# A change to a kernel

A Trainium2 kernel in raw Bass. Each change is traced through the code before it is run; then its result is given, and at the end why.

## The inputs

From the reference program:

~~~python
D_MODEL = 1024
BATCH = 1
SEQ = 256
DEPTH = 2
CHUNK = 64
N_A_LAYERS = DEPTH // 2
N_B_LAYERS = DEPTH - N_A_LAYERS
EPS = 1e-6
MA_HEADS = 8
MA_QK = 64
MA_V = D_MODEL // MA_HEADS
MA_CONV = 4
MA_QK_COLS = 2 * MA_HEADS * MA_QK
MA_PROJ = MA_QK_COLS + 2 * D_MODEL + 2 * MA_HEADS
SB_HEADS = 16
SB_DIM = D_MODEL // SB_HEADS
SB_BLOCK = 128
PEER_HEADS = 8
PEER_NKEYS = 128
PEER_EXPERTS = PEER_NKEYS * PEER_NKEYS
PEER_QDIM = 256
PEER_TOPK = 16
PEER_BLOCK = 128
PLE_DIM = 256
N_MIXERS = 2
D_FF = 2816
FFN_HALF = 0.5
MLA_HEADS = 16
MLA_Q_RANK = 512
MLA_KV_RANK = 256
MLA_NOPE = 64
MLA_ROPE = 32
MLA_V = 64
ROPE_THETA = 10000.0
FOX_HEADS = 16
FOX_HEAD_DIM = 64
Q_BLOCK = 128
N_MLA_LAYERS = (DEPTH + N_MIXERS - 1) // N_MIXERS
N_FOX_LAYERS = DEPTH // N_MIXERS
_drawn_inputs = setup_inputs
def setup_inputs(seed=0):
    out = dict(first_inputs(seed))
    for name, value in second_inputs(seed + 1).items():
        if name != "x":
            out[name + "_2"] = value
    return out
def setup_inputs(seed=0):
    import zlib
    import numpy as np
    out = dict(_drawn_inputs(seed))
    spreads = {}
    factors = {'ada_b': 3.315,
     'norm_mix_g': 6.409,
     'norm_ffn_g': 4.495,
     'ma_hnorm_g': 7.991,
     'kv_ada_b': 8.0,
     'kv_norm_g': 8.0,
     'k_norm_g': 8.0,
     'sb_q_norm_g': 8.0,
     'mla_g_q_lat_2': 3.612,
     'mla_g_qn_2': 3.76,
     'mla_g_kn_2': 3.477,
     'fox_g_qn_2': 3.949,
     'fox_g_kn_2': 3.056,
     'g_ple_2': 5.648}
    for name, (base, spread) in spreads.items():
        noise = np.random.default_rng([zlib.crc32(name.encode()), seed]).standard_normal(out[name].shape)
        drawn = base * np.exp(spread * noise) if base else spread * noise
        out[name] = __import__('jax').numpy.asarray(drawn.astype(out[name].dtype))
    for name, factor in factors.items():
        out[name] = (out[name] * factor).astype(out[name].dtype)
    return out
~~~

## The kernel

This version passes the check below. Parts that the changes do not touch are left out, as marked.

~~~python
import math
from contextlib import ExitStack
import numpy as np
import concourse.bass as bass
from concourse import mybir
F32 = mybir.dt.float32
F32R = mybir.dt.float32r
I32 = mybir.dt.int32
U32 = mybir.dt.uint32
ALU = mybir.AluOpType
ACT = mybir.ActivationFunctionType
AX = mybir.AxisListType
P = 128
S = 256
NT = S // P
D = 1024
KD = D // P
TW = 512
EPS = 1e-6
HUGE = 3.0e38
MASKED = 1.0e30
MH, MQK, MV = 8, 64, 128
SH, SD = 16, 64
PH, PK, PTOP = 8, 128, 16
PSLOTS = PH * PTOP
FF = 2816
FB = FF // P
AH = 16
MLA_Q, MLA_KV, NOPE, ROPE, AV = 512, 256, 64, 32, 64
MLA_D = NOPE + ROPE
FOX_D = 64
HG = 4
RING = 6
UNIT = 2 * TW
# ... lines 35 to 41 stand in the diff
    ctx = ExitStack()
    with ctx:
        def sb(name, shape, dt=F32):
            return ctx.enter_context(nc.sbuf_tensor("sb_" + name, shape, dt))
        def sem(name):
            return ctx.enter_context(nc.semaphore(name))
        X = sb("x", [P, NT, D])
        H = sb("h", [P, NT, D])
        xt_at = nc.sbuf_base
        XT = (sb("xT_hi", [P, KD, S], F32R), sb("xT_lo", [P, KD, S], F32R))
        XTF = nc.alloc_sbuf_tensor_at("sb_xT_whole", [P, 2 * KD * S], F32, offset=xt_at)
        MOD = sb("mod", [P, 6 * D])
        GAIN = sb("gain", [P, 2, D])
        w_at = nc.sbuf_base
        W = sb("w", [P, RING, UNIT])
# ... lines 57 to 61 left out
        KVMOD = sb("kvmod", [P, 2 * D])
# ... lines 63 to 67 left out
        after = sb("after", [P, P])
# ... lines 69 to 96 left out
        def part(start, *shape, of=None):
            n = int(np.prod(shape))
            assert start + n <= ARENA, (start, shape)
            v = (A if of is None else of)[:, start:start + n]
            if len(shape) == 2:
                v = v.rearrange("p (a b) -> p a b", b=shape[1])
            elif len(shape) == 3:
                v = v.rearrange("p (a b c) -> p a b c", b=shape[1], c=shape[2])
            elif len(shape) == 4:
                v = v.rearrange("p (a b c e) -> p a b c e", b=shape[1], c=shape[2], e=shape[3])
            return v
# ... lines 108 to 110 left out
        def modulation(c):
            if c < 24:
                at_ = c % 12 * TW
                return MOD[:, at_:at_ + TW], c % 12 in (2, 3, 8, 9)
            return KVMOD[:, (c - 24) * TW:(c - 23) * TW], c >= 26
# ... lines 116 to 127 left out
        def linear(name, kc, tiles, width, out, fetch=None, root=None, soft=False, x=XT, of=None):
            stage("linear", weights=name, kc=kc, tiles=tiles, width=width, out=out, fetch=fetch, root=root, soft=soft,
# ... lines 130 to 141 left out
        def model_prep(gain, soft=True, row=False):
            prep((lambda t: X[:, t, :], KD, gain, 0, 0), soft=soft, row=row)
        def model_norm(gain, shift=None, scale=None, ada=()):
            norm(lambda t: X[:, t, :], D, gain, shift, scale, ada=ada)
        def mod(i):
            return MOD[:, i * D:(i + 1) * D]
        def copy_to(dst, width=TW):
            return lambda t, j: ("copy", dst[:, t, j * width:(j + 1) * width])
        def residual(gate):
            return lambda t, j: ("residual", X[:, t, j * TW:(j + 1) * TW],
                                 None if gate is None else gate[:, j * TW:(j + 1) * TW])
        def ffn(name, gain, soft=True):
            model_prep(gain, soft=soft, row=True)
            stage("ffn", weights=name, soft=True)
# ... lines 156 to 158 left out
        m_o = part(6160, NT, D)
        m_h = part(8208, NT, D)
        stage("linearT", weights="ma_w_qk", tiles=2, dst=m_qk, soft=True)
        linear("ma_w_vo", KD, 4, TW, lambda t, j: ("copy by ACT", m_v[:, t, 4 * j:4 * j + 4, 0:MV]) if j < 2
               else ("sigmoid", m_o[:, t, (j - 2) * TW:(j - 1) * TW]))
        stage("gates", weights="ma_w_g", groups=2, m=MH, ada=(6, 7, 8))
# ... lines 165 to 170 left out
        stage("linearT", weights="peer_w_q0", tiles=4, dst=(part(0, 16, S, of=AR), part(4096, 16, S, of=AR)), soft=True)
        stage("subkeys", weights="sub_keys0", soft=True)
# ... lines 173 to 177 left out
        gains.append(("norm_ffn_g1", D))
        def embed(i):
            model_prep(f"g_ple{i}")
            e_g, e_p = part(0, NT, D), part(2048, NT, 256)
# ... lines 182 to 184 left out
            linear(f"ple_proj{i}", 2, 2, TW,
                   lambda t, j: ("residual", X[:, t, j * TW:(j + 1) * TW], e_g[:, t, j * TW:(j + 1) * TW]),
# ... lines 187 to 193 left out
        a_kn = MOD[:, 0:2 * D].rearrange("p (t n) -> p t n", t=NT)
        a_v = MOD[:, 2 * D:4 * D].rearrange("p (t n) -> p t n", t=NT)
# ... lines 196 to 200 left out
        stage("attend", qT=a_qT, kT=a_kT, dk=MLA_D, begun=1, soft=True,
              probs=[part(3 * TW * g, 3 * TW) for g in range(4)], probT=[KVMOD[:, 0:3 * TW], part(6144, 3 * TW)],
# ... lines 203 to 207 left out
        model_prep("g_mix_1", row=True)
        f_k = part(0, NT, D)
        f_q = part(2048, NT, AH, FOX_D + 1)
        f_v = part(4128, NT, D)
        f_qT, f_kT = part(6176, AH, S), part(10272, AH, S)
        stage("fox_in", soft=True, sources=[("fox_w_in", n) for n in range(8, 16)] + [("fox_w_in", n) for n in range(4)] +
              [("fox_w_g", 0)] + [("fox_w_in", n) for n in (*range(4, 8), *range(16, 24))])
        stage("attend", qT=f_qT, kT=f_kT, dk=FOX_D + 1, begun=2, soft=True,
              probs=[part(x, 3 * TW) for x in (0, 1536, 14368, 15904)], probT=[KVMOD[:, 0:3 * TW], MOD[:, D:D + 3 * TW]],
              v=lambda s, h: f_v[:, s, h * AV:(h + 1) * AV])
        linear("fox_w_o", KD, 2, TW, residual(None), soft=True)
        ffn("ffn2_1", "g_ffn2_1")
        embed(1)
        stage_done = sem("stage_done")
# ... lines 222 to 227 stand in the diff
        decay_moved = sem("decay_moved")
        stored = sem("stored")
        w_loaded = [sem(f"w_loaded{q}") for q in range(RING)]
        unit_used = sem("unit_used")
        hi_ready = sem("hi_ready")
        lo_ready = sem("lo_ready")
        names = ["bank_ready", "bank_free0", "bank_free1", "rms_ready", "h_ready", "sq_ready", "sum_ready", "scaled_ready",
                 "turned", "turned_taken0", "turned_taken1",
                 "gates_in", "log_in", "log_out", "scan_ready", "rowsT_ready", "rows_taken", "floor_ready",
                 "decay_spread", "exponent_ready", "exp_ready", "scores_ready", "scores_taken", "probs_ready", "pv_ready",
                 "pv_taken", "max_ready", "probsT_ready",
                 "probsT_taken0", "probsT_taken1", "conv_ready",
                 "hidden_gate", "hidden_silu", "hidden_raw",
                 "x_added", "chunk_turned", "chunk_hi", "chunk_lo", "root_ready", "rs_ready", "diag_ready", "rs_spread",
                 "row_ready", "gains_turned", "gates_scaled", "hidden_hi", "hidden_ready",
                 "cond_ready", "angles_ready", "sines_ready", "key_roots", "keys_ready", "roped", "decay_ready", "h_in_psum", "top_shifted", "top_exp", "picked",
# ... lines 244 to 250 left out
        SEM = {n: sem(n) for n in names}
        row_loaded = [sem(f"row_loaded{q}") for q in range(ROWS)]
# ... lines 253 to 319 left out
        for st in STAGES:
# ... lines 321 to 332 left out
        for st, after_ in zip(STAGES, STAGES[1:] + [{}]):
# ... lines 334 to 336 left out
        for n, st in enumerate(STAGES):
# ... lines 338 to 362 left out
        for st in STAGES[1:]:
            groups.append(groups[-1] + (not st.get("soft")))
        def at(st, name, n=0):
# ... lines 366 to 368 left out
        def loaded(r):
            return row_loaded[r % ROWS], 16 * (r // ROWS + 1)
# ... lines 371 to 410 left out
                        best=more(heads, PTOP), best_at=more(heads * PTOP).bitcast(U32),
                        row=more(heads * PTOP).bitcast(U32), col=more(heads * PTOP).bitcast(U32),
                        rowf=more(heads * PTOP), colf=more(heads * PTOP),
                        exp_row=more(heads * PTOP), exp_col=more(heads * PTOP), sums=more(heads))
        SCORE = part(12288, 16, PK)
        LATE_SCORE = PS[:, 4:8, :].rearrange("p a b -> p (a b)")
        PICK_FIRST = picking(0, SCORE, part(0, PH, PTOP * PTOP), part(4096, PH, PTOP, PTOP), A[:, 10240:12288])
        PICK_SECOND = picking(1, LATE_SCORE.rearrange("p (b c) -> p b c", c=PK),
                              LATE_SCORE.rearrange("p (b c) -> p b c", c=PTOP * PTOP),
                              LATE_SCORE.rearrange("p (h a b) -> p h a b", a=PTOP, b=PTOP), WHF[:, 2048:4096])
        def pick_half(t, half):
            both = PS[:, 5:7, :].rearrange("p a b -> p (a b)")
            return picking(t, w_score, both.rearrange("p (b c) -> p b c", c=PTOP * PTOP),
                           both.rearrange("p (h a b) -> p h a b", a=PTOP, b=PTOP), WHF[:, 4096:5120],
# ... lines 425 to 431 stand in the diff
        WEIGHTS = part(16896, NT, PSLOTS)
        EXPERTF = part(17152, NT, PSLOTS)
        LISTED = part(17408, NT, PSLOTS).bitcast(I32)
        w_kT = XTF[:, 0:2048].rearrange("p (a b) -> p a b", b=S)
        w_v = XTF[:, 2048:4096].rearrange("p (a b) -> p a b", b=D)
        w_xT = WHF[:, 0:1024].rearrange("p (a b) -> p a b", b=P)
        w_xqT = WHF[:, 4096:5120].rearrange("p (a b) -> p a b", b=P)
        w_k, w_q = WHF[:, 1024:2048], WHF[:, 2048:3072]
        w_k2, w_q2 = WHF[:, 3072:4096], WHF[:, 4096:5120]
        w_qT = WHF[:, 3072:4096].rearrange("p (a b) -> p a b", b=P)
        w_log, w_lost = WHF[:, 0:1024], WHF[:, 1024:2048]
        w_att = [WHF[:, 2048:3072], WHF[:, 4096:5120]]
        w_query = WHF[:, 1024:2048].rearrange("p (a b) -> p a b", b=TW)
        w_queryT = WHF[:, 2048:4096].rearrange("p (a b) -> p a b", b=P)
# ... lines 446 to 471 left out
        f_l, f_e, f_c = (MOD[0:16, n * S:(n + 1) * S] for n in range(3))
# ... lines 473 to 487 left out
        r_ang = small[:, 64:128]
        r_turn = small[:, 128:192]
        r_cs = small[:, 192:256]
# ... lines 491 to 493 left out
        q_squares = [x[:, 0:AH * MLA_D] for x in (KVMOD, MOD[:, 4 * D:6 * D])]
# ... lines 495 to 500 left out
        rope_loaded = sem("rope_loaded")
        gains_loaded = sem("gains_loaded")
# ... lines 503 to 505 left out
        def split_hi(act, st, q, turn=0):
# ... lines 507 to 514 left out
        def upper_part(act, st, q, turn=0):
# ... lines 516 to 519 left out
        def split_lo(dve, st, q, turn=0):
# ... lines 521 to 523 left out
        def lower_part(eng, e, st, q, turn=0):
# ... lines 525 to 530 left out
        def _(sp):
            def load(st, n, pos, turn):
                sp.wait_ge(unit_used, turn * RING + pos + 1)
                src = d[st["weights"]][n] if isinstance(n, int) else \
                    d[st["weights"]][bass.ds(n, 1)].rearrange("a p n -> (a p) n")
                sp.dma_start(W[:, pos % RING, 0:st["floats"]], src).then_inc(w_loaded[pos % RING], 16)
            for st in STAGES:
                units, pos = st["units"], st["unit0"]
                turns = units // RING if units >= 2 * RING and not st.get("sources") else 0
                if turns:
                    with sp.Fori(0, turns) as i:
                        for q in range(RING):
                            load(st, i * RING + q, pos + q, i)
                for q in range(turns * RING, units):
                    if st.get("sources"):
                        name, n = st["sources"][q]
                        sp.wait_ge(unit_used, pos + q + 1)
                        sp.dma_start(W[:, (pos + q) % RING, 0:st["floats"]], d[name][n]
                                     ).then_inc(w_loaded[(pos + q) % RING], 16)
                    else:
                        load(st, q, pos + q, 0)
                for n, (name, idx, floats) in enumerate(st.get("loads", ())):
                    sp.wait_ge(unit_used, pos + n + 1)
                    sp.dma_start(W[:, (pos + n) % RING, 0:floats], d[name][idx]
                                 ).then_inc(w_loaded[(pos + n) % RING], 16)
                for n, c in enumerate(st.get("ada", ())):
# ... lines 557 to 563 stand in the diff
                                     d["ada_w0"][4 * c + u] if c < 12 else d["ada_w1"][4 * (c - 12) + u]
                                     ).then_inc(w_loaded[pos % RING], 16)
            sp.wait_ge(stage_done, 4 * (groups[-1] + 1))
            sp.dma_start(d["out"], X[:, :, :]).then_inc(stored, 16)
            sp.wait_ge(stored, 16)
        @block.gpsimd
        def _(pool):
            pool.memset(ident[:, :], 0.0)
            pool.memset(ones[:, :], 1.0)
            pool.memset(never[:, :], 0.0)
            pool.memset(causal[:, :], 0.0)
            pool.memset(zrow[:, :].bitcast(F32), 0.0)
            pool.memset(warm[:, :].bitcast(F32), 1.0)
            pool.memset(groups_sum[:, :], 0.0)
            pool.memset(eps[:, :], EPS)
# ... lines 579 to 600 left out
            pool.drain().then_inc(consts_ready, 1)
            pool.memset(own_column[:, :, :], 0.0)
            pool.drain()
            pool.affine_select(out=own_column[:, :, :], in_=own_column[:, :, :], compare_op=ALU.not_equal, fill=1.0,
                               base=0, pattern=[[1, 32], [-1, 32]], channel_multiplier=0)
            pool.drain().then_inc(consts_ready, 1)
            def weave(st):
                def claim(name, count):
                    pool.wait_ge(SEM[name], count)
                    pool.sem_inc(SEM["claimed"], 1)
                for r in range(8 * PSLOTS):
                    w, n = r // PSLOTS, r % PSLOTS
                    layer, t, kind = window(w)
                    if kind == 0 and w and n in ((0,) if w == 2 else (0, PSLOTS // 2)):
                        claim("picked", at(st, "picked", {2: 1, 4: 2, 6: 4}[w] + (n > 0)))
                    if kind and n == 0:
                        claim("listed", w // 2 + 1)
# ... lines 618 to 625 stand in the diff
                pool.wait_ge(SEM["key_roots"], at(st, "key_roots", 1))
                for t in range(NT):
                    root = rs[:, t * AH:(t + 1) * AH].unsqueeze(2)
                    for lo, hi, x in source(t):
                        ins = pool.tensor_tensor(k(t)[:, :, lo:hi], x, root.to_broadcast([P, AH, hi - lo]), ALU.mult)
                ins.then_inc(SEM["keys_ready"], 1)
            def mla_in(st):
                keys_scaled(st, lambda t: a_k[:, t, :, :], lambda t: (
                    (0, NOPE, a_kn[:, t, :].rearrange("p (h e) -> p h e", e=NOPE)),
                    (NOPE, MLA_D, r_pe[:, t, :].unsqueeze(1).to_broadcast([P, AH, ROPE]))))
            def fox_in(st):
                k = lambda t: f_k[:, t, :].rearrange("p (h e) -> p h e", e=FOX_D)
                keys_scaled(st, k, lambda t: ((0, FOX_D, k(t)),))
            for st in STAGES:
# ... lines 640 to 662 left out
        def _(pe):
            mm, tr = nc.tensor.matmul, nc.tensor.transpose
            pe.wait_ge(consts_ready, 1)
# ... lines 666 to 968 left out
            def weave(st):
                def gather(w, k):
                    layer, t, kind = window(w)
                    if w == 0 and k == 4:
                        pe.wait_ge(gains_loaded, 16 * (len(column_gains) + 10))
                        for n, x in enumerate((mod(1), KVMOD[:, D:2 * D], mod(0), KVMOD[:, 0:D])):
# ... lines 975 to 977 left out
                        tr(PS[:, 3, 0:88], w_gains[0:88, :], ident[0:88, 0:88]).then_inc(SEM["gains_turned"], 1)
                    if kind == 0:
                        if k == 8:
                            pe.wait_ge(SEM["picked"], at(st, "picked", (0, 1, 3, 5)[w // 2]))
                            tr(PS[:, 2, 0:P], EXPERTF[:, t, :], ident[:, :]).then_inc(SEM["list_turned"], 1)
                        return
                    if k == 0:
                        pe.wait_ge(SEM["weights_ready"], w // 2 + 1)
                        tr(PS[:, 2, P:2 * P], WEIGHTS[:, t, :], ident[:, :]).then_inc(SEM["weights_turned"], 1)
                        if w // 2:
                            pe.wait_ge(SEM["mix_taken"], w // 2)
                    if k % 8 == 0:
                        pe.wait_ge(SEM["wide_ready"], 4 * (w // 2) + k // 8 + 1)
                    for g in range(TICK):
                        pe.wait_ge(*loaded(w * PSLOTS + TICK * k + g))
# ... lines 993 to 999 stand in the diff
                def chain(t):
                    turns, cols, units = 14 * t, 12 * t, st["unit0"] + len(st["loads"]) // NT * t
                    def turned(src, jobs=2):
                        nonlocal turns
                        for b in range(jobs):
                            if turns >= 2:
                                pe.wait_ge(SEM["tile_taken"], turns - 1)
                            for c in range(4):
                                ins = tr(PS[:, 3 + turns % 2, c * P:(c + 1) * P],
                                         src[:, (4 * b + c) * P:(4 * b + c + 1) * P], ident[:, :])
                            ins.then_inc(SEM["tile_turned"], 1)
                            turns += 1
                    def column(x=w_xT):
                        nonlocal cols, units
# ... lines 1014 to 1232 left out
        def _(act):
# ... lines 1234 to 1238 left out
                act.dma_start(GAIN[:, n % 2, 0:width], d[name].partition_broadcast(P)).then_inc(gain_loaded[n % 2], 16)
            act.dma_start(ccol[:, :], d["c"]).then_inc(cond_loaded, 16)
            for c0, c1, name in ((0, 12, "ada_b0"), (12, 24, "ada_b1"), (24, 28, "kv_ada_b")):
                for b in range(2):
                    act.dma_start(PARTIAL[SUMS + c0:SUMS + c1, b, :], d[name].rearrange("(c n) -> c n", n=TW)
                                  ).then_inc(bias_loaded, 16)
            load_gain(0)
            act.wait_ge(cond_loaded, 16)
            f(ccol[:, :], ccol[:, :], ACT.Silu).then_inc(SEM["cond_ready"], 1)
            act.dma_start(bias8[0:MH, :], d["ma_b_if"]).then_inc(inputs_loaded, 16)
            act.dma_start(bias16[:, :], d["fox_b_f"]).then_inc(inputs_loaded, 16)
            act.dma_start(m_cw, d["conv_w"]).then_inc(inputs_loaded, 16)
            act.dma_start(posi[:, :], d["positions"]).then_inc(rope_loaded, 16)
            for n, name in enumerate(("mla_g_qn", "mla_g_kn")):
# ... lines 1253 to 1260 stand in the diff
                if st.get("ahead"):
                    for q in range(st["ahead"]["split_before"]):
                        upper_part(act, st["ahead"], q)
            def prep(st):
                n = 0
                if st["woven"]:
                    act.wait_ge(SEM["picked"], at(st, "picked"))
                    ahead(st)
                for p in st["parts"]:
                    for c in range(p["chunks"]):
                        act.wait_ge(SEM["chunk_turned"], at(st, "chunk_turned", n + 1))
                        f(XT[0][:, p["xt"] + c, :], PS[:, st["bank0"] + n % 4, n // 4 * S:(n // 4 + 1) * S], ACT.Copy,
                          scale=gain_cols[:, p["gain"] + c:p["gain"] + c + 1]).then_inc(SEM["chunk_hi"], 1)
                        n += 1
# ... lines 1275 to 1287 left out
            def linear(st):
# ... lines 1289 to 1291 left out
                for q in range(per):
                    split_hi(act, st, q)
                for j in range(st["tiles"]):
                    for q in range((j + 1) * per, min((j + 2) * per, st["units"])):
                        split_hi(act, st, q)
                    if j == st["tiles"] - 1:
                        ahead(st)
                    if j == 0:
                        roots_spread(st, 0)
                        if st["root"] is not None:
                            act.wait_ge(SEM["rs_ready"], at(st, "rs_ready"))
                    for t in range(NT):
                        what, dst, *_ = st["out"](t, j)
                        if what in ("sigmoid", "copy by ACT") or (what == "copy" and t == 0):
                            if t == 0:
# ... lines 1307 to 1312 stand in the diff
                            func = ACT.Sigmoid if what == "sigmoid" else ACT.Copy
                            if st["root"] is None:
                                ins = f(dst, src, func)
                            else:
                                ins = f(dst, src, func, scale=tok_rs[:, 2 * st["root"] + t:2 * st["root"] + t + 1])
                            ins.then_inc(SEM[f"bank_free{t}"], 1)
                    if j == 0 and st["fetch"]:
                        act.wait_ge(SEM["side_turned"], at(st, "side_turned", 1))
                        f(st["fetch"][2][0], PS[:, 0, :].rearrange("p (a b) -> p a b", b=S), ACT.Copy
                          ).then_inc(SEM["side_hi"], 1)
            def linearT(st):
                parts_ = isinstance(st["dst"], tuple)
                for q in range(4):
                    split_hi(act, st, q)
                for j in range(st["tiles"]):
                    for q in range(4 * j + 4, min(4 * j + 8, st["units"])):
                        split_hi(act, st, q)
                    for b in range(0, 4, 1 if parts_ else 2):
                        n = 4 * j + b
                        if b == 3:
                            act.wait_ge(unit_used, used(st["unit0"] + 4 * j + 3))
                        else:
                            act.wait_ge(SEM["bank_ready"], at(st, "bank_ready", 3 * j + b + 1))
                        f((st["dst"][0] if parts_ else st["dst"])[:, n, :], PS[:, n % 8, 0:S], ACT.Copy
                          ).then_inc(SEM["turned_taken0"], 1)
            def log_sigmoid_in(m, pre, a, e):
                f(a[0:m, :], pre[0:m, :], ACT.Abs)
                act.drain()
                f(e[0:m, :], a[0:m, :], ACT.Exp, scale=-1.0)
# ... lines 1342 to 1348 stand in the diff
                f(g_i[0:MH, :], PS[0:MH, 0, 0:S], ACT.Identity, bias=bias8[0:MH, 0:1])
                f(g_f[0:MH, :], PS[0:MH, 1, 0:S], ACT.Identity, bias=bias8[0:MH, 1:2])
                act.drain().then_inc(SEM["gates_in"], 1)
                log_sigmoid_in(MH, g_f, g_t, g_e)
                modulations(st)
                act.wait_ge(SEM["rowsT_ready"], at(st, "rowsT_ready", 1))
                f(m_floor, PS[:, 3, 0:NT * MH].rearrange("p (a b) -> p a b", b=MH), ACT.Exp
                  ).then_inc(SEM["floor_ready"], 1)
            def taken(st, jobs):
                n = 0
                for _, chunks, width, dst in jobs:
                    for t in range(NT):
                        for c0 in range(0, chunks, 4):
                            if n % 2 == 0 or isinstance(dst, tuple):
                                c1 = min(c0 + 4, chunks)
                                act.wait_ge(SEM["turned"], at(st, "turned", n + 1))
                                f((dst[0] if isinstance(dst, tuple) else dst)[0:width, c0:c1, t * P:(t + 1) * P],
                                  PS[0:width, n % 8, 0:(c1 - c0) * P].rearrange("p (a b) -> p a b", b=P),
                                  ACT.Copy).then_inc(SEM["turned_taken0"], 1)
                            n += 1
            def split_ahead(st):
                if st["next"]:
                    for q in range(st["next"]["split_before"]):
                        upper_part(act, st["next"], q)
            def turn(st):
                split_ahead(st)
                taken(st, st["jobs"])
            def norm(st):
# ... lines 1377 to 1383 stand in the diff
                    act.drain()
                    f(rms[:, t:t + 1], ss[:, t:t + 1], ACT.Sqrt, scale=1.0 / w, bias=eps[:, 0:1]
                      ).then_inc(SEM["rms_ready"], 1)
                modulations(st)
                split_ahead(st)
                taken(st, [(None, w // P, P, XT)])
            def headnorm(st):
                if st["gain"] + 1 < len(gains):
                    load_gain(st["gain"] + 1)
                n, m = st["heads"] * st["hd"], NT * st["heads"]
                src = st["sides"][0][0]
                for t in range(NT):
                    f(H[:, t, 0:n], heads_of(src, t, n), ACT.Square).then_inc(SEM["sq_ready"], 1)
                act.wait_ge(SEM["sum_ready"], at(st, "sum_ready", NT))
# ... lines 1398 to 1453 left out
            def weave(st):
# ... lines 1455 to 1457 left out
                def gather(w, k):
                    layer, t, kind = window(w)
# ... lines 1460 to 1476 left out
                    if w == 0 and k == 4:
                        act.wait_ge(SEM["gains_turned"], 1)
# ... lines 1479 to 1502 left out
                def chain(t):
                    turns, cols, units = 14 * t, 12 * t, st["unit0"] + len(st["loads"]) // NT * t
                    def stats(n):
                        act.wait_ge(SEM["x_ready"], 2 * t + n + 1)
                        f(H[:, t, :], X[:, t, :], ACT.Square, accum_out=ss[:, ROOT:ROOT + 1])
                        act.drain()
                        f(rms[:, ROOT:ROOT + 1], ss[:, ROOT:ROOT + 1], ACT.Sqrt, scale=1.0 / D, bias=eps[:, 0:1]
# ... lines 1510 to 1634 left out
            def mla_in(st):
# ... lines 1636 to 1676 left out
                block_taken(st, 6, 0, a_v[:, 0, TW:D], 2)
            def fox_in(st):
# ... lines 1679 to 1686 left out
                block_taken(st, 1, 0, f_k[:, 0, TW:D], 0)
# ... lines 1688 to 1714 left out
                block_taken(st, 5, 0, f_v[:, 0, TW:D], 0)
# ... lines 1716 to 1768 left out
            for st in STAGES:
# ... lines 1770 to 1772 left out
                if st["kind"] in ("weave", "ffn", "mlstm") or \
                        st["kind"] == "linear" and st["weights"].startswith("ple_gate"):
# ... lines 1775 to 1778 left out
        def _(dve):
            v = nc.vector
            tt, ts, stt, cp = v.tensor_tensor, v.tensor_scalar, v.scalar_tensor_tensor, v.tensor_copy
            dve.wait_ge(consts_ready, 1)
            def rope_angles():
                half = ROPE // 2
                dve.wait_ge(rope_loaded, 16 * 4)
                cp(r_pos, posi[:, :])
                dve.drain()
                ang = r_ang.rearrange("p (c t n) -> p c t n", c=2, n=half)
                turns = r_turn.rearrange("p (c t n) -> p c t n", c=2, n=half)
                for t in range(NT):
                    ts(ang[:, 1, t, :], r_freq, r_pos[:, t:t + 1], None, ALU.mult)
                dve.drain()
                ts(turns[:, 1, :, :], ang[:, 1, :, :], 1.0 / (2 * math.pi), None, ALU.mult)
                dve.drain()
                cp(r_int, r_turn[:, 32:64])
                dve.drain()
                cp(r_turn[:, 32:64], r_int)
                dve.drain()
                big = 6.28125
                stt(ang[:, 1], turns[:, 1], -big, ang[:, 1], ALU.mult, ALU.add)
                dve.drain()
                stt(ang[:, 1], turns[:, 1], -(2 * math.pi - big), ang[:, 1], ALU.mult, ALU.add)
                dve.drain()
                ts(ang[:, 0], ang[:, 1], math.pi / 2, None, ALU.add)
                dve.drain()
                for above, sign in ((ALU.is_gt, -1.0), (ALU.is_lt, 1.0)):
                    ts(r_turn, r_ang, -sign * math.pi, sign * 2 * math.pi, above, ALU.mult)
                    dve.drain()
# ... lines 1809 to 1815 stand in the diff
                        lower_part(dve, nc.vector, st["ahead"], q)
            def prep(st):
                n = 0
                for p in st["parts"]:
                    for c in range(p["chunks"]):
                        dve.wait_ge(SEM["chunk_hi"], at(st, "chunk_hi", n + 1))
                        stt(XT[1][:, p["xt"] + c, :], PS[:, st["bank0"] + n % 4, n // 4 * S:(n // 4 + 1) * S],
                            gain_cols[:, p["gain"] + c:p["gain"] + c + 1], XT[0][:, p["xt"] + c, :].bitcast(F32),
                            ALU.mult, ALU.subtract).then_inc(SEM["chunk_lo"], 1)
                        n += 1
                if not st["woven"]:
                    ahead(st)
                for m, p in enumerate(st["parts"]):
                    r = slice(2 * p["root"], 2 * p["root"] + 2)
                    dve.wait_ge(SEM["root_ready"], at(st, "root_ready", m + 1))
                    v.reciprocal(tok_rs[:, r], tok_rms[:, r]).then_inc(SEM["rs_ready"], 1)
                dve.drain()
                if st["row"]:
                    for t in range(NT):
                        ins = ts(f_diag[:, t, :], ident[:, :], tok_rs[:, t:t + 1], None, ALU.mult)
                    ins.then_inc(SEM["diag_ready"], 1)
            def pool_split(st):
                if st["turned"] and st.get("split_before"):
                    dve.wait_ge(lo_ready, st["split0"] + st["split_before"])
            def linear(st):
                per = st["kc"] // 2
                pool_split(st)
                for q in range(per):
                    split_lo(dve, st, q)
# ... lines 1845 to 1850 stand in the diff
                        what, dst, *gate = st["out"](t, j)
                        if what == "residual" or (what == "copy" and t == 1):
                            if t == 0:
                                dve.wait_ge(SEM["bank_ready"], at(st, "bank_ready", j + 1))
                            else:
                                dve.wait_ge(unit_used, used(st["unit0"] + (j + 1) * per - 1))
                            src = PS[:, st["pairs"][j % PAIRS][t], 0:st["width"]]
                            if what == "copy":
                                if len(dst.shape) == 3:
                                    src = src.rearrange("p (a b) -> p a b", b=dst.shape[2])
                                if st["root"] is None:
                                    ins = cp(dst, src)
                                else:
                                    ins = ts(dst, src, tok_rs[:, 2 * st["root"] + t:2 * st["root"] + t + 1], None, ALU.mult)
# ... lines 1865 to 1969 left out
            def headnorm(st):
                heads, hd, times = st["heads"], st["hd"], st["times"]
                n, m, src = heads * hd, NT * heads, st["sides"][0][0]
                for t in range(NT):
                    dve.wait_ge(SEM["sq_ready"], at(st, "sq_ready", t + 1))
                    v.tensor_reduce(out=ss[:, t * heads:(t + 1) * heads],
                                    in_=H[:, t, 0:n].rearrange("p (h e) -> p h e", e=hd), axis=AX.X, op=ALU.add
                                    ).then_inc(SEM["sum_ready"], 1)
                r = rs[:, 0:m]
                dve.wait_ge(SEM["rms_ready"], at(st, "rms_ready", 1))
                v.reciprocal(r, rms[:, 0:m])
                dve.drain()
                for t in range(NT):
                    x = heads_of(src, t, n).rearrange("p (h e) -> p h e", e=hd)
                    tt(x, x, r[:, t * heads:(t + 1) * heads].unsqueeze(2).to_broadcast([P, heads, hd]), ALU.mult)
                dve.drain()
                gain_wait(st)
                for t in range(NT):
                    x = heads_of(src, t, n)
                    tt(x, x, GAIN[:, st["gain"] % 2, 0:n], ALU.mult)
                dve.drain()
                for t in range(NT):
# ... lines 1992 to 1998 stand in the diff
                        dve.drain()
                        ins = stt(m_conv[:, b, back:S], m_qk[:, b, 0:S - back], m_cw[:, b, 3 - back:4 - back],
                                  m_conv[:, b, back:S], ALU.mult, ALU.add)
                    ins.then_inc(SEM["conv_ready"], 1)
            def mlstm(st):
                def exponent(h):
                    b = h % 2
                    dve.wait_ge(SEM["decay_spread"], at(st, "decay_spread", h + 1))
                    for s in range(2):
                        cols = slice(0, S) if s == 0 else slice(S, S + P)
                        src = PS[:, b, 0:S] if s == 0 else PS[:, b, P:S]
                        stt(m_w[:, b, cols], src, -1.0,
                            m_rT[:, s, h:h + 1].to_broadcast([P, S if s == 0 else P]), ALU.mult, ALU.add)
                    dve.drain()
# ... lines 2013 to 2082 left out
            def chosen(st, b, n):
# ... lines 2084 to 2095 left out
                for place, half, out in ((b["rowf"], 0, b["exp_row"]), (b["colf"], 1, b["exp_col"])):
# ... lines 2097 to 2101 left out
                    v.tensor_reduce(out=out.rearrange("p (h k) -> p h k", k=PTOP), in_=hot, axis=AX.X, op=ALU.add)
# ... lines 2103 to 2108 left out
                v.tensor_reduce(out=b["sums"], in_=b["best"], axis=AX.X, op=ALU.add)
# ... lines 2110 to 2116 left out
                best_halves(PICK_FIRST)
                dve.wait_ge(unit_used, used(STAGES[st["n"] - 1]["unit0"]))
                best_pairs(PICK_FIRST)
                chosen(st, PICK_FIRST, 0)
            def weave(st):
                def pick(b, n):
                    best_halves(b)
                    best_pairs(b)
                    chosen(st, b, n)
                def gather(w, k):
                    layer, t, kind = window(w)
                    if kind == 0:
                        if k == 0:
                            dve.wait_ge(SEM["h_in_psum"], w // 2 + 1)
# ... lines 2131 to 2137 stand in the diff
                        if k == 20:
                            dve.wait_ge(SEM["list_turned"], w // 2 + 1)
                            cp(LISTED[:, t, :].rearrange("p (j g) -> p j g", g=4),
                               PS[:, 2, 0:P].rearrange("p (g j) -> p j g", g=4)).then_inc(SEM["listed"], 1)
                    elif k == 0:
                        dve.drain().then_inc(SEM["dots_ready"], 1)
                        dve.wait_ge(SEM["gelu_ready"], w // 2 + 1)
                        tt(WEIGHTS[:, t, :], GELU[:, t, :], GATE[:, t, :], ALU.mult).then_inc(SEM["weights_ready"], 1)
                        dve.wait_ge(SEM["weights_turned"], w // 2 + 1)
                        if w // 2:
                            dve.wait_ge(SEM["mix_free"], w // 2 * PSLOTS)
                        if w == 1:
                            dve.wait_ge(consts_ready, 2)
                        turned = PS[:, 2, P:2 * P].rearrange("p (g j) -> p j g", g=4)
# ... lines 2152 to 2157 left out
                def last_mix_in():
                    dve.wait_ge(SEM["mix_free"], 4 * PSLOTS)
                    for c in range(2):
# ... lines 2161 to 2163 left out
                        tt(X[:, 1, cols], X[:, 1, cols], H[:, 1, cols], ALU.add).then_inc(SEM["x_ready"], 1)
                def mix_in(t, layer):
                    dve.wait_ge(SEM["mix_free"], (2 * layer + t + 1) * PSLOTS)
                    tt(H[:, t, :], PS[:, 0:2, :].rearrange("p a b -> p (a b)"), mod(5) if layer else GATE0, ALU.mult
                       ).then_inc(SEM["mix_taken"], 1)
                    dve.drain()
                    tt(X[:, t, :], X[:, t, :], H[:, t, :], ALU.add).then_inc(SEM["x_ready"], 1)
                def chain(t):
                    x, h, nb = X[:, t, :], H[:, t, :], t + 1
# ... lines 2173 to 2177 left out
                    def norm(shift, scale):
                        k = st["gain"]
                        g = GAIN[:, k % 2, 0:D]
# ... lines 2181 to 2206 left out
                    for n, y in enumerate((w_k2, w_q2)):
                        dve.wait_ge(SEM["head_squares"], 2 * t + n + 1)
                        ins = v.tensor_reduce(out=ss[:, n * SH:(n + 1) * SH], in_=y.rearrange("p (h e) -> p h e", e=SD),
                                              axis=AX.X, op=ALU.add)
# ... lines 2211 to 2272 left out
            def sums(st, n, src, dst, width):
                dve.wait_ge(SEM["sq_ready"], at(st, "sq_ready", n))
                return v.tensor_reduce(out=dst, in_=src.rearrange("p (h e) -> p h e", e=width), axis=AX.X, op=ALU.add)
# ... lines 2276 to 2279 left out
            def rope_tables():
                dve.wait_ge(SEM["sines_ready"], 1)
                cs = r_cs.rearrange("p (c t n) -> p c t n", c=2, t=NT)
# ... lines 2283 to 2316 left out
            def mla_in(st):
# ... lines 2318 to 2351 left out
                block_taken(st, 6, a_v[:, 1, TW:D], 2, 13)
            def fox_in(st):
# ... lines 2354 to 2359 left out
                block_taken(st, 1, f_k[:, 1, TW:D], 0, 7)
# ... lines 2361 to 2385 left out
                block_taken(st, 5, f_v[:, 1, TW:D], 0, 24)
            def shifted(st, g):
# ... lines 2388 to 2397 left out
                v.tensor_reduce(out=nmax[:, 0:HG], in_=early, axis=AX.X, op=ALU.max, negate=True)
                v.tensor_reduce(out=nmax[:, HG:2 * HG], in_=late, axis=AX.X, op=ALU.max, negate=True)
# ... lines 2400 to 2440 left out
            def ffn(st):
# ... lines 2442 to 2457 left out
                for c in range(2):
                    for t in range(NT):
                        x = X[:, t, c * TW:(c + 1) * TW]
# ... lines 2461 to 2469 left out
def kernel(**inputs):
# ... lines 2471 to 2481 left out
    def swiglu(w_in, w_out):
        g, u, down = blocks(w_in[:, :FF]), blocks(w_in[:, FF:]), w_out.reshape(FB, P, D)
# ... lines 2484 to 2492 left out
    for i in range(2):
# ... lines 2494 to 2500 left out
        t[f"peer_u{i}"] = a["peer_u"][i]
        t[f"peer_v{i}"] = a["peer_v"][i]
# ... lines 2503 to 2512 left out
    t["ma_w_qk"] = tiles(w[:, :D], TW)
    t["ma_w_vo"] = tiles(w[:, D:3 * D], TW)
    t["ma_w_g"] = np.concatenate([padded(w[:, 3 * D:3 * D + MH]), padded(w[:, 3 * D + MH:])])
# ... lines 2516 to 2535 left out
    t["fox_w_in"] = tiles(w[:, :3 * D], TW)
    t["fox_w_g"] = padded(w[:, 3 * D:])
# ... lines 2538 to 2549 left out
    d["out"] = nc.dram_tensor("out_0", (P, NT, D), F32, kind="ExternalOutput").ap()
# ... lines 2551 to 2553 left out
    return np.ascontiguousarray(out.transpose(1, 0, 2)).reshape(1, S, D)
~~~

## The check

Each version is built for the chip and then run in the instruction-level simulator with its race detector on. The run must end, and the outputs must be finite and agree with the reference within bounds. A version can fail by a data race, a semaphore race, a deadlock, NaN or inf, wrong values, a read of memory that it has not written, or a refusal by the build. The simulator fills memory that was never written with NaN and refuses most reads of bytes that still belong to an earlier tile. The race detector takes semaphore waits and drains, with what follows from them, as order. Queue order serves between TensorE's matmuls and transposes, except in the row-tile case below; on another engine it does not order a compute instruction's write after an earlier compute instruction's read, whatever the distance. It also counts as data races, when nothing orders them, two engines on one PSUM bank and 32-partition quadrant, reads included; two matmuls from different row tiles of one tiling mode into one bank and quadrant; and two Pool instructions in which different Q7 cores both read or both write the same 16 partitions, the cores being counted from each operand's start partition. A wait on an engine's compute instruction covers its earlier compute instructions. Most reads of SBUF or PSUM bytes last written under another tensor's name are refused, padding included.

## Change 1, to the kernel above

~~~diff
--- before.py
+++ after.py
@@ -35,7 +35,7 @@
 PAIRS = 3
 AHEAD = 1
 EARLY = 3
-ROWS = 12
+ROWS = 16
 TICK = 4
 TICKS = PSLOTS // TICK
 def build(nc, d):
@@ -222,6 +222,7 @@
         consts_ready = sem("consts_ready")
         inputs_loaded = sem("inputs_loaded")
         cond_loaded = sem("cond_loaded")
+        x_loaded = sem("x_loaded")
         gain_loaded = [sem("gain_loaded0"), sem("gain_loaded1")]
         bias_loaded = sem("bias_loaded")
         fetched = sem("fetched")
@@ -425,7 +426,10 @@
                            half * PH // 2, PH // 2)
         GATE = part(18176, NT, PSLOTS)
         EXPERT = part(17920, NT, PSLOTS).bitcast(I32)
-        ROW = part(0, ROWS, D)
+        ROW = part(0, 12, D)
+        def row_at(r):
+            n = r % ROWS
+            return ROW[:, n, :] if n < 12 else (KVMOD if n < 14 else MOD)[:, n % 2 * D:(n % 2 + 1) * D]
         WIDE = part(12288, 32, 4, 32)
         DOTS = part(16384, NT, PSLOTS)
         GELU = part(16640, NT, PSLOTS)
@@ -557,7 +561,7 @@
                     for u in range(KD // 2):
                         pos = st["ada0"] + 4 * n + u
                         if pos == RING:
-                            sp.dma_start(X[:, :, :], d["x"]).then_inc(inputs_loaded, 16)
+                            sp.dma_start(X[:, :, :], d["x"]).then_inc(x_loaded, 16)
                         if pos >= RING:
                             sp.wait_ge(unit_used, pos + 1)
                         sp.dma_start(W[:, pos % RING, :],
@@ -618,8 +622,10 @@
                     if r >= ROWS:
                         before_, n_ = (r - ROWS) // PSLOTS, (r - ROWS) % PSLOTS
                         claim("mix_free" if before_ % 2 else "expert_free", before_ // 2 * PSLOTS + n_ + 1)
+                    if r == 12:
+                        claim("gains_turned", 1)
                     pool.indirect_dma_start(
-                        ROW[:, r % ROWS, :], None, d[("peer_v" if kind else "peer_u") + str(layer)],
+                        row_at(r), None, d[("peer_v" if kind else "peer_u") + str(layer)],
                         bass.IndirectOffsetOnAxis(ap=(LISTED if kind else EXPERT)[:, t, n:n + 1], axis=0)
                     ).then_inc(row_loaded[r % ROWS], 16)
             def keys_scaled(st, k, source):
@@ -993,7 +999,7 @@
                     for c in range(2):
                         for g in range(TICK):
                             ins = mm(PS[32 * g:32 * g + 32, c, :], WIDE[:, k, g, :],
-                                     ROW[:, (w * PSLOTS + TICK * k + g) % ROWS, c * TW:(c + 1) * TW],
+                                     row_at(w * PSLOTS + TICK * k + g)[:, c * TW:(c + 1) * TW],
                                      start=k == 0, stop=k == TICKS - 1)
                             if c == 1:
                                 ins.then_inc(SEM["mix_free"], 1)
@@ -1253,8 +1259,6 @@
                 act.dma_start(r_gain[:, n * ROPE:(n + 1) * ROPE], d[name][NOPE:MLA_D].partition_broadcast(P)
                               ).then_inc(rope_loaded, 16)
             act.dma_start(r_freq, d["rope_freq"].partition_broadcast(P)).then_inc(rope_loaded, 16)
-            act.wait_ge(SEM["angles_ready"], 1)
-            f(r_cs, r_ang, ACT.Sin).then_inc(SEM["sines_ready"], 1)
             def load_table(func):
                 f(unread[:, :], eps[:, :], func)
             def ahead(st):
@@ -1307,6 +1311,9 @@
                                 act.wait_ge(SEM["bank_ready"], at(st, "bank_ready", j + 1))
                             else:
                                 act.wait_ge(unit_used, used(st["unit0"] + (j + 1) * per - 1))
+                            if st["weights"] == "ma_w_vo" and (t, j) == (0, 2):
+                                act.wait_ge(SEM["angles_ready"], 1)
+                                f(r_cs, r_ang, ACT.Sin).then_inc(SEM["sines_ready"], 1)
                             src = PS[:, st["pairs"][j % PAIRS][t], 0:st["width"]]
                             if len(dst.shape) == 3:
                                 src = src.rearrange("p (a b) -> p a b", b=dst.shape[2])
@@ -1342,7 +1349,7 @@
                 act.drain()
                 f(e[0:m, :], e[0:m, :], ACT.Ln, bias=1.0).then_inc(SEM["log_out"], 1)
             def gates(st):
-                act.wait_ge(inputs_loaded, 16 * 4)
+                act.wait_ge(inputs_loaded, 16 * 3)
                 for g in range(st["groups"]):
                     split_hi(act, st, g)
                 act.wait_ge(unit_used, used(st["unit0"] + st["groups"] - 1))
@@ -1377,7 +1384,7 @@
                 if st["gain"] + 1 < len(gains):
                     load_gain(st["gain"] + 1)
                 if st["n"] == 0:
-                    act.wait_ge(inputs_loaded, 16 * 4)
+                    act.wait_ge(x_loaded, 16)
                 w = st["width"]
                 for t in range(NT):
                     f(st["dst"](t), st["src"](t), ACT.Square, accum_out=ss[:, t:t + 1])
@@ -1809,7 +1816,6 @@
                     tt(r_ang, r_ang, r_turn, ALU.add)
                     dve.drain()
                 ts(r_ang, r_ang, 3.1415925, -3.1415925, ALU.min, ALU.max).then_inc(SEM["angles_ready"], 1)
-            rope_angles()
             def ahead(st):
                 if st.get("ahead"):
                     for q in range(st["ahead"]["split_before"]):
@@ -1845,6 +1851,8 @@
                 for j in range(st["tiles"]):
                     for q in range((j + 1) * per, min((j + 2) * per, st["units"])):
                         split_lo(dve, st, q)
+                    if st["weights"] == "ma_w_vo" and j == 0:
+                        rope_angles()
                     if j == st["tiles"] - 1:
                         ahead(st)
                     for t in range(NT):
@@ -1992,7 +2000,7 @@
                     x = heads_of(src, t, n)
                     tt(x, x, times[:, t, :], ALU.mult)
             def conv(st):
-                dve.wait_ge(inputs_loaded, 16 * 4)
+                dve.wait_ge(inputs_loaded, 16 * 3)
                 for b in range(8):
                     ts(m_conv[:, b, :], m_qk[:, b, :], m_cw[:, b, 3:4], None, ALU.mult)
                     for back in (1, 2, 3):
@@ -2131,7 +2139,7 @@
                         for n in range(TICK * k, TICK * k + TICK):
                             r = w * PSLOTS + n
                             dve.wait_ge(*loaded(r))
-                            x = ROW[:, r % ROWS, :]
+                            x = row_at(r)
                             v.tensor_tensor_reduce(out=x, in0=x, in1=PS[:, 0:2, :].rearrange("p a b -> p (a b)"), scale=1.0, scalar=0.0, op0=ALU.mult,
                                                    op1=ALU.add, accum_out=DOTS[:, t, n:n + 1]
                                                    ).then_inc(SEM["expert_free"], 1)
~~~

### Trace

1. The hunks, in order.
- `ROWS` goes from 12 to 16, so `row_loaded` has four more semaphores.
- `x_loaded` is a new semaphore.
- `ROW` stays 12 slots of the arena. `row_at` puts slots 12 and 13 in KVMOD halves 0 and 1, and slots 14 and 15 in `MOD[:, 0:D]` and `MOD[:, D:2*D]`.
- The X load now increments `x_loaded`.
- Pool claims `gains_turned` at r == 12 and gathers into `row_at(r)`.
- The PE mix matmuls read `row_at`.
- ACT's Sin leaves the prologue and enters `linear` for `ma_w_vo` at (t, j) == (0, 2).
- `gates` and `conv` wait for 48 on `inputs_loaded`; the stage-0 norm waits for 16 on `x_loaded`.
- DVE's `rope_angles()` leaves the prologue and enters `linear` for `ma_w_vo` at j == 0.
- DVE's dot products use `row_at`.

2. Is the slot map sound? n = 12 gives `KVMOD[:, 0:D]`, 13 gives `KVMOD[:, D:2*D]`, 14 gives `MOD[:, 0:D]`, 15 gives `MOD[:, D:2*D]`. KVMOD is [P, 2*D] and MOD is [P, 6*D], both F32 like the arena, so all four are distinct and in bounds. The arena rows end at 12*1024 = 12288, where WIDE starts. Had `ROW` grown to 16 slots it would have run over WIDE, but it is `part(0, 12, D)`.

3. Slot reuse. For r = 16, before_ = 0 and n_ = 0, so Pool waits `expert_free` >= 1, the increment of the DVE reduction on row 0. For r = 28 it waits `expert_free` >= 13, the reader of row 12 in KVMOD. For r = 144 (w = 1), the reused row is 128, before_ = 1, so it waits `mix_free` >= 1, the c == 1 matmul of that row; the c == 0 matmul is earlier on PE and the wait covers it. For r = 272, before_ = (272-16)//128 = 2, giving `expert_free` >= 129, the first reduction of window 2. For r = 1023, the reused row is 1007, before_ = 7 and n_ = 111, giving `mix_free` >= 3*128+112 = 496. Each names exactly the reader of the old row.

4. Load counts. `loaded(r)` is `row_loaded[r % ROWS]` with 16*(r//16+1): 16 for r = 12, 32 for r = 28, 1024 for r = 1023. The second DMA on one semaphore is issued only after the reader of the first has signalled, and that reader waited for the full count. The Trainium skill's DMA page warns that two DMAs in flight sharing a semaphore can satisfy a wait early; here each slot has its own and never holds two in flight.

5. Who uses KVMOD and MOD[0:2D] when rows 12 to 15 land? PE at w == 0, k == 4 walks `(mod(1), KVMOD[:, D:2 * D], mod(0), KVMOD[:, 0:D])`, which is exactly the four borrowed kilofloat blocks, and then issues `tr(PS[:, 3, 0:88], ...).then_inc(SEM["gains_turned"], 1)`. Pool claims that before row 12, and rows 13 to 15 follow on its queue. The wait covers the earlier PE reads. The writers of these modulation values had to be ordered before those PE reads already, so they precede the gather too. The body of the loop (lines 975 to 977) is left out.

6. Are these values read again later? `mix_in` uses `mod(5) if layer else GATE0`, columns 5120 to 6144, outside the borrowed part. The chain is largely left out, including the arguments of its `norm(shift, scale)`. The columns formed from shift and scale of both the model and the KV norm indicate that the first norm applies them per column. The printed lines show no later reader of MOD[0:2D] or KVMOD inside weave. This stays the least covered place.

7. Can the new claim deadlock? DVE at tick 3 of window 0 waits rows 12 to 15, which wait for PE's tick 4. PE in window 0 has kind == 0, so ticks 0 to 3 take no wait in the printed lines; tick 4 waits `gains_loaded` only. The `picked` wait is at k == 8, after the increment. The chain of tile 0 needs `x_ready`, which follows the mix of window 1, so it cannot stand before tick 4. `h_in_psum` for w = 0 is needed at DVE tick 0, before the loop of interest, and needs no row. ACT's own `gains_turned` wait at k == 4 is a second waiter on a value that never falls. No cycle is found. Where the gain DMAs are issued is left out.

8. `claim` also does `pool.sem_inc(SEM["claimed"], 1)`. The number of claims changes: reuse claims go from 1012 to 1008, plus one for gains. No printed line waits on `claimed`; a hidden consumer cannot be judged.

9. After weave, MOD and KVMOD are rewritten: `a_kn` is MOD[0:2D], and `probT` uses KVMOD. The last row readers are PE matmuls of window 7, and `last_mix_in` waits `mix_free` >= 4*PSLOTS = 512. The later stages consume PE results produced after those matmuls, so their waits cover them. The tensors keep their own names, so no foreign-name read arises.

10. Inputs. ACT issues `bias8`, `bias16` and `m_cw` on `inputs_loaded`: three DMAs, 48. X was the fourth, now on `x_loaded`. The waits in `gates` and `conv` become 16*3, the full total. The first X reader printed is the ACT Square of norm at st["n"] == 0, behind `x_loaded` >= 16. DVE's normalisation needs ACT's `rms_ready` and inherits the order. A wait of 64 surviving in an omitted line would hang; none is visible. `bias16` for `fox_in` comes after ACT's full wait in `gates`.

11. Rope on DVE. `rope_loaded` >= 64 matches posi, two gains and `r_freq`, all issued by ACT in its prologue. For `ma_w_vo`, per = 4 and units = 16; DVE splits 0 to 3, then 4 to 7, then runs `rope_angles`. ACT splits 0 to 3 and 4 to 7 at the start of its j = 0, then 8 to 11 and 12 to 15 before its `angles_ready` wait at j = 2. DVE therefore never needs a split that stands behind the Sin. PE needs DVE's splits of later units, which resume after the angles. No cycle.

12. Is the Sin reached and only once? For j = 2 the output is "sigmoid", so the ACT branch is entered; t == 0 goes once. Its r_ang operand is final, since the last `ts` carries `angles_ready`. `r_cs` is written before `sines_ready`, and `rope_tables` waits for that. The call of `rope_tables` is left out, but its definition lies beside `mla_in`, far after this stage. `r_gain` users after DVE's rope wait still have the 64 behind them.

13. Could the late rope clobber something in `small[:, 64:256]`? The three views cover 64 to 256. Other uses of these columns are in omitted lines; none printed overlaps. The later Sin reads PSUM nowhere and leaves the bank logic alone. It may cost table loads, which affects time only.

14. Operand legality: the new row slots are SBUF F32 tensors of 128 partitions starting at partition 0, legal for the gather, for DVE and for the moving operand. The PE output stays at column tiles 32*g. The five extra semaphores count against the 256 on the core, of which some are reserved; the total cannot be formed from the printed lines.

15. Weighing. No printed line yields a fault. The riskiest new access is the gather of row 12 into KVMOD while PE may still turn it, closed by `claim("gains_turned", 1)` against the PE transpose that follows those reads. What remains is an omitted reader of MOD[0:2D] or KVMOD, which would give a race, or an omitted wait count. The forecast is a pass.

Verdict before the run: it passes the check (chance of passing: 80 in 100).

### Result

The version failed with a data race.

~~~text
RaceCondition: Single-core race (core 0)
READ(sb_eps) without proper synchronization with prior op WRITE(sb_eps) which is Pool instruction #12, but this READ is only synchronized with Pool instructions through #4.
Prior Instruction I-1105 :  PL Memset out=[dt.float32@sb_eps_set:[[1, 128], [1, 1]]] mode=Const constant=897988541 
Current Instruction I-13460 : ACT Activation out=[dt.float32@sb_rms_set:[[64, 128], [1, 1]]] in=[dt.float32@sb_ss_set:[[64, 128], [1, 1]], dt.float32@sb_eps_set:[[1, 128], [1, 1]], 0.0009765625, 0] func=ActivationFunctionType.Sqrt  update:S[rms_ready]++1
~~~

## Trying a fix

The message pairs Pool's memset of `eps`, Pool instruction #12 (I-1105; 897988541 is the bit pattern of 1e-6), with an ACT Sqrt (I-13460), which is ordered after Pool only through #4. Scale 0.0009765625 is 1/1024, so this fits the `norm` line with `bias=eps[:, 0:1]`. Before the change, ACT's prologue waited for `angles_ready`; DVE signals that in `rope_angles()`, after its `wait_ge(consts_ready, 1)`, and Pool's drain behind the memsets signals `consts_ready`. The change moved ACT's wait to `ma_w_vo`, behind the first norm, and `x_loaded` covers only the X load. ACT needs its own order after the constants. The old place in the prologue covers `norm`, `load_table` and every later constant read.

~~~diff
--- before.py
+++ after.py
@@ -1260,4 +1260,5 @@
                               ).then_inc(rope_loaded, 16)
             act.dma_start(r_freq, d["rope_freq"].partition_broadcast(P)).then_inc(rope_loaded, 16)
+            act.wait_ge(consts_ready, 1)
             def load_table(func):
                 f(unread[:, :], eps[:, :], func)
~~~

The drain behind Pool's constant memsets gives the first `consts_ready` increment, so ACT's Sqrt now follows #12. The second increment is ordered after the first on Pool, so waiting for 1 stays safe, as on PE and DVE. The old chain already made ACT wait for this point, so no new cycle arises, and no semaphore is added. The risk left is a fault the early stop hid: an unprinted user of the small rope columns or of the borrowed KVMOD and MOD blocks. Chance of passing: 80 in 100.

The patched version passed the check.

The run confirms that the one added wait orders ACT behind Pool's constants; the patched version was not run on a chip. It cures the fault and keeps the whole change, giving up only ACT's freedom to pass the prologue before those constants. "every later constant read" holds for the constants written before the first `consts_ready` increment, which precedes the memset of `own_column`.

## Why change 1 failed

The rule is the check's: a read needs a wait or drain that reaches the earlier write. The Trainium skill's architecture page agrees that engines run in parallel and synchronize only through semaphores. Before the change DVE's `angles_ready` carried Pool's order to ACT. A chip has the same hazard: the bias could be stale. The wait for X probably hides it in time (not run).

The trace in hindsight. The wait counts of steps 11 and 12 hold, and so does their finding that the moved work makes no cycle, but they stopped short. They followed the moved rope work and Sin forward, to the operand, `sines_ready` and a possible cycle, and never listed what the removed `act.wait_ge(SEM["angles_ready"], 1)` had ordered for ACT instructions between the old place and the new one.

Step 10 visited the stage-0 norm but asked only who loads X. The Sqrt beside it has a second operand, written by Pool, and that operand was not traced. The printed code showed it: ACT's printed prologue and `norm` hold no wait on `consts_ready`, while DVE has one near the start of its program, ahead of the old `rope_angles()` call.

Step 15 said that no printed line yields a fault and called an omitted reader or wait count the only remaining risk. Both were false. The slot, reuse and wait arithmetic of steps 2 to 4 and 8 recounts correctly, and the patched version, which leaves those lines alone, passed.

To carry over. When a cross-engine wait is moved later, list every operand the engine reads or writes between the old place and the new one, constants such as a bias tile included. For each that another engine or a DMA wrote or read earlier, find a remaining wait that reaches the conflicting access, directly or through a chain, since the moved wait may have carried another engine's order.
